# A change to a kernel

A Trainium2 kernel in Tile. Each change is traced through the code before it is run; then its result is given, and at the end why.

## The inputs

From the reference program:

~~~python
D_MODEL = 2048
BATCH = 1
SEQ = 1024
DEPTH = 1
DEC_BATCH = 1
DEC_SEQ = 512
PAST_LEN = 128
N_META = 16
MIX_WIDTH = D_MODEL
F_GROUPS = 4
F_GROUP_DIM = 128
F_WIDTH = F_GROUPS * F_GROUP_DIM
MLA_HEADS = 8
Q_LORA = 768
KV_LORA = 512
QK_NOPE = 128
QK_ROPE = 64
V_HEAD = 128
MLA_WIDTH = MLA_HEADS * V_HEAD
ROPE_THETA = 10000.0
DIFF_HEADS = 4
DIFF_QK = 64
DIFF_V = 2 * DIFF_QK
DIFF_WIDTH = DIFF_HEADS * DIFF_V
REL_BUCKETS = 32
REL_MAX_DIST = 128
Q_BLOCK = 128
NORM_EPS = 1e-6
IN_SIZES = [F_WIDTH, Q_LORA, KV_LORA, QK_ROPE,
            DIFF_HEADS * 2 * DIFF_QK, DIFF_HEADS * 2 * DIFF_QK, DIFF_WIDTH, MIX_WIDTH]
IN_WIDTH = sum(IN_SIZES)
IN_SPLITS = [int(v) for v in np.cumsum(IN_SIZES[:-1])]
kernel_name = 'hybrid_fnet_mla_diffattn_encoder'
_drawn_inputs = setup_inputs
def setup_inputs(seed: int = 0) -> dict:
    key = jax.random.key(seed)
    ks = jax.random.split(key, 20)
    nrm = jax.random.normal
    f32 = jnp.float32
    return {
        'x_prompt': nrm(ks[0], (BATCH, SEQ, D_MODEL), f32),
        'x_sample': nrm(ks[1], (DEC_BATCH, DEC_SEQ, D_MODEL), f32),
        'meta_tokens': nrm(ks[2], (N_META, D_MODEL), f32),
        'rel_bias': 0.1 * nrm(ks[3], (REL_BUCKETS, DIFF_HEADS), f32),
        'final_norm': 1.0 + 0.01 * nrm(ks[4], (D_MODEL,), f32),
        'norm_w': 1.0 + 0.01 * nrm(ks[5], (DEPTH, D_MODEL), f32),
        'w_in': nrm(ks[6], (DEPTH, D_MODEL, IN_WIDTH), f32) * D_MODEL ** -0.5,
        'w_fmix': nrm(ks[7], (DEPTH, F_GROUPS, F_GROUP_DIM, F_GROUP_DIM), f32) * F_GROUP_DIM ** -0.5,
        'q_norm': 1.0 + 0.01 * nrm(ks[8], (DEPTH, Q_LORA), f32),
        'w_uq': nrm(ks[9], (DEPTH, Q_LORA, MLA_HEADS * (QK_NOPE + QK_ROPE)), f32) * Q_LORA ** -0.5,
        'kv_norm': 1.0 + 0.01 * nrm(ks[10], (DEPTH, KV_LORA), f32),
        'w_ukv': nrm(ks[11], (DEPTH, KV_LORA, MLA_HEADS * (QK_NOPE + V_HEAD)), f32) * KV_LORA ** -0.5,
        'lam_q1': 0.1 * nrm(ks[12], (DEPTH, DIFF_QK), f32),
        'lam_k1': 0.1 * nrm(ks[13], (DEPTH, DIFF_QK), f32),
        'lam_q2': 0.1 * nrm(ks[14], (DEPTH, DIFF_QK), f32),
        'lam_k2': 0.1 * nrm(ks[15], (DEPTH, DIFF_QK), f32),
        'diff_norm': 1.0 + 0.01 * nrm(ks[16], (DEPTH, DIFF_V), f32),
        'w_o': nrm(ks[17], (DEPTH, MIX_WIDTH, D_MODEL), f32) * MIX_WIDTH ** -0.5,
    }
def setup_inputs(seed=0):
    import zlib
    import numpy as np
    out = dict(_drawn_inputs(seed))
    spreads = {}
    factors = {'rel_bias': 12.562,
     'final_norm': 187.014,
     'norm_w': 8.0,
     'q_norm': 28.314,
     'kv_norm': 30.299,
     'lam_q1': 3.529,
     'lam_q2': 200.0,
     'diff_norm': 200.0}
    for name, (base, spread) in spreads.items():
        noise = np.random.default_rng([zlib.crc32(name.encode()), seed]).standard_normal(out[name].shape)
        drawn = base * np.exp(spread * noise) if base else spread * noise
        out[name] = __import__('jax').numpy.asarray(drawn.astype(out[name].dtype))
    for name, factor in factors.items():
        out[name] = (out[name] * factor).astype(out[name].dtype)
    return out
~~~

## The kernel

This version passes the check below. Parts that the changes do not touch are left out, as marked.

~~~python
import math
from contextlib import ExitStack
import numpy as np
import concourse.bass as bass
from concourse import mybir
from concourse.masks import make_identity
F32 = mybir.dt.float32
F32R = mybir.dt.float32r
AF = mybir.ActivationFunctionType
ALU = mybir.AluOpType
AX = mybir.AxisListType
PSUM = bass.MemoryType.PSUM
DRAM = bass.MemoryType.DRAM
P = 128
D = 2048
NM = 16
KD = D // P
MLA_H = 8
DIFF_H = 4
MLA_SCALE = 1.0 / math.sqrt(192.0)
LAM_INIT = 0.2
NDELTA = 2064
DELTA0 = -1039
KINDS = [("cq", 6, False), ("ckv", 4, True), ("kr", 1, True), ("uf", 4, True),
# ... lines 25 to 30 left out
NBLK = _n
class Group:
    def __init__(self, i, s, nq, meta, chunk, nchunk, sc, fr, fch, fw, early, pebufs, btbufs):
        self.early = early
        self.pebufs, self.btbufs = pebufs, btbufs
# ... lines 36 to 41 left out
        self.fr, self.fch, self.fw = fr, fch, fw
        self.half = s // 2
G1 = Group(0, 1040, 1024, True, 126, 8, [(0, 0, 346), (512, 346, 346), (1024, 692, 348)], 105, 5, 260, 2, 5, 1)
G2 = Group(1, 528, 512, False, 124, 4, [(0, 0, 264), (512, 264, 264)], 89, 3, 264, 1, 5, 2)
class K:
    def __init__(self, tc, ins, outs):
        self.tc = tc
        self.nc = tc.nc
        self.ins = ins
        self.outs = outs
        self.scr = [{}, {}]
        self.uid = 0
# ... lines 54 to 56 left out
    def t(self, pool, shape, tag, dt=F32, bufs=None):
        kw = {} if bufs is None else {"bufs": bufs}
        return pool.tile(shape, dt, tag=tag, name=self.nm(tag), **kw)
    def split(self, hi, lo, src, scale=None):
        nc = self.nc
        if scale is None:
            nc.scalar.copy(hi, src)
            nc.vector.tensor_tensor(lo, src, hi.bitcast(F32), ALU.subtract)
        else:
            nc.scalar.activation(hi, src, AF.Copy, scale=scale)
            nc.vector.scalar_tensor_tensor(lo, src, scale, hi.bitcast(F32), ALU.mult, ALU.subtract)
    def rms_cols(self, sp, pp, acc, n, denom, eps):
        nc = self.nc
        ch = 104 if n == 1040 else 128
        m = n // ch
        ps = self.t(pp, [P, 512], "T")
        for c in range(m):
            nc.tensor.matmul(ps[0:ch, c:c + 1], acc[:, c * ch:(c + 1) * ch], self.ones, start=True, stop=True)
        v = self.t(sp, [P, 16], "rc", bufs=4)
        nc.vector.tensor_scalar(v[0:ch, 0:m], ps[0:ch, 0:m], 1.0 / denom, eps, ALU.mult, ALU.add)
        r = self.t(sp, [P, 16], "rc", bufs=4)
        nc.gpsimd.tensor_tensor(r[0:ch, 0:m], v[0:ch, 0:m], self.mhalf[0:ch, 0:m], ALU.pow)
        return r, ch, m
    def rms_rows(self, pp, cols, rb):
        nc = self.nc
        r, ch, m = cols
        for c0 in range(0, m, 4):
            k = min(4, m - c0)
            pb = self.t(pp, [P, 512], "T")
            for c in range(k):
                nc.tensor.transpose(pb[:, c * ch:(c + 1) * ch],
                                    r[0:ch, c0 + c:c0 + c + 1].broadcast_to([ch, P]), self.ident[0:ch, 0:ch])
            nc.scalar.copy(rb[:, c0 * ch:(c0 + k) * ch], pb[:, 0:k * ch])
# ... lines 90 to 111 left out
        ls = self.t(cp, [P, 2], "ls")
# ... lines 113 to 119 left out
    def scratch(self, dp):
        for g in (G1, G2):
# ... lines 122 to 132 left out
            for b in range(16):
                s["y", b] = self.t(dp, [P, g.nq], f"y{b}_{g.i}")
        self.bvec = self.t(dp, [DIFF_H, NDELTA], "bvec")
    def w_order(self):
        out = []
        def block(name, b, step, nk):
            return [(self.ins[name][b], k0, step) for k0 in range(0, nk, step)]
        for g in (G1, G2):
            ups = [p for b in range(12) for p in block("wuq", b, 3, 6)] + [p for b in range(16) for p in block("wukv", b, 4, 4)]
            first = [block("win", b, 4, KD) for b in range(g.early)]
            ins = [p for ps in zip(*first) for p in ps]
            ins += [p for b in range(g.early, NBLK) for p in block("win", b, 4, KD)]
            out += ins + ups
        for _ in range(3):
            out += [p for b in range(16) for p in block("wo", b, 4, KD)]
        return out
    def next_w(self):
        nc = self.nc
        while len(self.w_ready) < 3 and self.w_next < len(self.w_list):
            src, k0, n = self.w_list[self.w_next]
            self.w_next += 1
            wr = self.t(self.wp, [P, 4, P], "wr")
            wh = self.t(self.wp, [P, 4, P], "wh", F32R)
            wl = self.t(self.wp, [P, 4, P], "wl", F32R)
            nc.sync.dma_start(wr[:, 0:n, :], src[:, k0:k0 + n, :])
            self.split(wh[:, 0:n, :], wl[:, 0:n, :], wr[:, 0:n, :])
            self.w_ready.append((wh, wl, k0, n))
        return self.w_ready.pop(0)
    def piece(self, w, accs, xh, xl, off, nk):
        wh, wl, k0, n = w
        for kk in range(n):
            k = k0 + kk
            for ip, (ww, x) in enumerate(((wh, xh), (wh, xl), (wl, xh))):
                for ps, c, m in accs:
                    self.nc.tensor.matmul(ps, ww[:, kk, :], x[k][:, off + c:off + c + m],
                                          start=(k == 0 and ip == 0), stop=(k == nk - 1 and ip == 2))
            yield 3 * sum(m for _, _, m in accs) / 2400.0
    def accs(self, pp, n):
        cuts = [(0, 348), (348, 346), (694, 346)] if n == 1040 else [(c, 512) for c in range(0, n, 512)]
        return [(self.t(pp, [P, 512], "A")[:, 0:m], c, m) for c, m in cuts]
    def project(self, accs, xh, xl, off, nk, step):
        for _ in range(0, nk, step):
            yield from self.piece(self.next_w(), accs, xh, xl, off, nk)
    def evac(self, dst, lst, rb, off):
        nc = self.nc
        for ps, c, n in lst:
            nc.vector.tensor_tensor(dst[:, c:c + n], ps, rb[:, off + c:off + c + n], ALU.mult)
    def inproj_load(self, g, xp, sp, pp):
        nc = self.nc
        n = 1040 if g.meta else 512
        t0 = 0 if g.meta else 1040
        xh, xl = [None] * KD, [None] * KD
        for k in reversed(range(KD)):
            xh[k] = self.t(xp, [P, n], f"xh{k}", F32R, 1)
            xl[k] = self.t(xp, [P, n], f"xl{k}", F32R, 1)
        acc = self.t(sp, [P, n], "ssq", bufs=1)
        rb = self.t(sp, [P, n], "rb", bufs=1)
        firsts = [self.accs(pp, g.nq) for _ in range(g.early)]
        def load(k):
            xr = self.t(sp, [P, n], "stage")
            nc.sync.dma_start(xr, self.ins["xt"][k * P:(k + 1) * P, t0:t0 + n])
            self.split(xh[k], xl[k], xr, self.g_in[:, k:k + 1])
            if k == 0:
                nc.scalar.activation(acc, xr, AF.Square)
            else:
                sq = self.t(sp, [P, n], "tmp")
                nc.scalar.activation(sq, xr, AF.Square)
                (nc.vector if k % 2 else nc.gpsimd).tensor_tensor(acc, acc, sq, ALU.add)
        def run():
            for k0 in range(0, KD, 4):
                ws = []
                for k in range(k0, k0 + 4):
                    load(k)
                if g.meta:
                    ws = [self.next_w() for _ in range(g.early)]
                    its = [self.piece(w, f, xh, xl, NM, KD) for w, f in zip(ws, firsts)]
                    for costs in zip(*its):
                        yield sum(costs)
                else:
                    yield from self.piece(self.next_w(), firsts[0], xh, xl, 0, KD)
        return (xh, xl, rb, firsts, acc), run()
    def inproj(self, g, loaded, sp, pp, hook=None):
# ... lines 215 to 217 left out
        xh, xl, rb, firsts, acc = loaded
        later = []
        blocks = [(name, b, cnt, m) for name, cnt, m in KINDS for b in range(cnt)]
        waiting = [(blk, f) for blk, f in zip(blocks, firsts)]
        sacc = None
        def finish(blk, lst):
# ... lines 224 to 229 left out
            if name in ("cq", "ckv"):
# ... lines 231 to 238 left out
                if b == cnt - 1:
# ... lines 240 to 242 left out
                    def rows():
                        r2 = self.t(sp, [P, n], "rb2", bufs=1)
                        self.rms_rows(pp, cols[0], r2)
                        s["r", name] = self.t(self.dp, [P, nn], f"r{name}_{g.i}")
                        nc.sync.dma_start(s["r", name], r2[:, 0:nn])
                    later.append((3, rows))
            elif name == "gate":
                th = self.t(sp, [P, n], "tmp")
                nc.scalar.activation(th[:, 0:nn], st[:, 0:nn], AF.Tanh, scale=0.5)
                nc.vector.scalar_tensor_tensor(th[:, 0:nn], th[:, 0:nn], 1.0, st[:, 0:nn], ALU.add, ALU.mult)
                nc.sync.dma_start(s[name, b], th[:, 0:nn])
            elif name == "kr":
                rt = self.rope_tab(sp, nn, 0 if g.meta else NM)
                ro = self.rope(sp, st, nn, n, rt)
                nc.sync.dma_start(s[name, b], ro[:, 0:nn])
            else:
                nc.sync.dma_start(s[name, b], st[:, 0:nn])
        cols0 = self.rms_cols(sp, pp, acc, n, float(D), 1e-6)
        ready = False
        for blk in blocks[len(firsts):]:
            name, b, cnt, m = blk
            if name == "uf" and b == 0 and hook:
                later.append((1, hook))
            lst = self.accs(pp, n if m else g.nq)
            first = True
            for c in self.project(lst, xh, xl, NM if (g.meta and not m) else 0, KD, 4):
                yield c
                if not ready and not first:
                    self.rms_rows(pp, cols0, rb)
                    for w in waiting:
                        finish(*w)
                    ready = True
                first = False
            finish(blk, lst)
            for i, (d, f) in enumerate(later):
                if d == 1:
                    f()
            later = [(d - 1, f) for d, f in later if d > 1]
        while later:
            for d, f in later:
                if d == 1:
                    f()
            later = [(d - 1, f) for d, f in later if d > 1]
    def rope_tab(self, sp, n, pos0):
        tabs = []
        for j in range(2):
            tb = self.t(sp, [P, n], f"rope{j}", bufs=1)
            self.nc.sync.dma_start(tb, self.ins["rope"][:, j, pos0:pos0 + n])
            tabs.append(tb)
        return tabs
    def rope(self, sp, a, nn, n, tabs):
        nc = self.nc
        sw = self.t(sp, [P, n], "tmp")
        for i, j in enumerate((32, 0, 96, 64)):
            nc.scalar.copy(sw[32 * i:32 * i + 32, 0:nn], a[j:j + 32, 0:nn])
        nc.vector.tensor_tensor(sw[:, 0:nn], sw[:, 0:nn], tabs[1], ALU.mult)
        ro = self.t(sp, [P, n], "tmp")
        nc.vector.tensor_tensor(ro[:, 0:nn], a[:, 0:nn], tabs[0], ALU.mult)
        nc.vector.tensor_tensor(ro[:, 0:nn], ro[:, 0:nn], sw[:, 0:nn], ALU.add)
        return ro
    def upproj_load(self, g, name, xp, sp):
        nc = self.nc
        isq = name == "cq"
        kk, nn, gam = (6, g.nq, self.g_q) if isq else (4, 1040 if g.meta else 512, self.g_kv)
        hs, ls = [], []
        for k in range(kk):
            raw = self.t(sp, [P, nn], "stage")
            nc.sync.dma_start(raw, self.scr[g.i][name, k])
            hi = self.t(xp, [P, nn], f"uh{name}{k}", F32R, 1)
            lo = self.t(xp, [P, nn], f"ul{name}{k}", F32R, 1)
            self.split(hi, lo, raw, gam[:, k:k + 1])
            hs.append(hi)
            ls.append(lo)
        return hs, ls
    def upproj(self, g, name, loaded, sp, pp):
        nc = self.nc
        s = self.scr[g.i]
        isq = name == "cq"
        kk, nn = (6, g.nq) if isq else (4, 1040 if g.meta else 512)
        hs, ls = loaded
        rb = self.t(sp, [P, nn], "rb", bufs=1)
        nc.sync.dma_start(rb, s["r", name])
        if isq:
            tabs = self.rope_tab(sp, nn, NM)
        for b in range(12 if isq else 16):
            ws = [self.next_w() for _ in range(2 if isq else 1)]
            st = self.t(sp, [P, nn], "stage")
            for c, m in ([(0, 348), (348, 346), (694, 346)] if nn == 1040 else [(c, 512) for c in range(0, nn, 512)]):
                acc = [(self.t(pp, [P, 512], "A")[:, 0:m], c, m)]
                for w in ws:
                    yield from self.piece(w, acc, hs, ls, 0, kk)
                self.evac(st, acc, rb, 0)
            if not isq:
                nc.sync.dma_start(s["vm" if b % 2 else "kn", b // 2], st)
            elif b < 8:
                nc.sync.dma_start(s["qn", b], st)
            else:
                nc.sync.dma_start(s["qr", b - 8], self.rope(sp, st, nn, nn, tabs))
    def load_keys(self, dst, g, name, b, rows=None):
        nc = self.nc
        parts = [(0, 0, 0, 1040)] if g.meta else [(0, 0, 0, 16), (1, 16, 0, 512)]
# ... lines 344 to 350 left out
    def fourier(self, g, sp, pp, gap):
# ... lines 352 to 354 left out
        S = g.s
        R = g.fr * g.fch
# ... lines 357 to 359 left out
        cs = self.t(sp, [P, 2, P], "cs", bufs=1)
        nc.sync.dma_start(cs, self.ins["dft"])
        loads = []
        def load(gi):
            u = self.t(sp, [P, S], "fu")
            self.load_keys(u, g, "uf", gi)
            wm = self.t(sp, [P, P], "fw")
            nc.sync.dma_start(wm, self.ins["wfmix"][gi])
            gt = self.t(sp, [P, g.nq], "fg")
            nc.sync.dma_start(gt, s["gate", gi])
            loads.append((u, wm, gt))
        load(0)
        for j in range(2):
            tb = self.t(sp, [g.fr, g.fch, 2, h], f"ft{j}", F32R, 1)
            nc.gpsimd.dma_start(tb, ft[j])
            tabs.append(tb)
        yield gap
        def prep(gi):
            u, wm, gt = loads[gi]
            ab_ps = self.t(pp, [P, 512], "T")
            for j in range(2):
                nc.tensor.matmul(ab_ps[:, j * P:(j + 1) * P], cs[:, j, :], wm, start=True, stop=True)
            ab = self.t(sp, [P, 2, P], "fab")
            nc.scalar.activation(ab, ab_ps[:, 0:256].rearrange("p (a b) -> p a b", a=2), AF.Copy, scale=norm)
# ... lines 384 to 397 left out
            for j in range(2):
                zh = self.t(sp, [g.fr, g.fch, P], f"fzh{j}", F32R)
                zl = self.t(sp, [g.fr, g.fch, P], f"fzl{j}", F32R)
                for c0 in range(0, g.fch, 4):
                    k = min(4, g.fch - c0)
                    ps = self.t(pp, [P, 512], "T")
                    for c in range(k):
                        nc.tensor.matmul(ps[0:g.fr, c * P:(c + 1) * P], xs[j][:, (c0 + c) * g.fr:(c0 + c + 1) * g.fr],
                                         ab[:, j, :], start=True, stop=True)
                    self.split(zh[:, c0:c0 + k, :], zl[:, c0:c0 + k, :],
                               ps[0:g.fr, 0:k * P].rearrange("p (a b) -> p a b", a=k))
                    yield gap / 2
                zs.append((zh, zl))
            return zs, gt
        def post(gi, zs, gt):
            ys = [self.t(sp, [P, h], f"fy{j}", bufs=1) for j in range(2)]
            for q in range(0, h, g.fw):
                yp = self.t(pp, [P, 1536], "S")
                for j, (zh, zl) in enumerate(zs):
                    o = yp[:, 512 * j:512 * j + g.fw]
                    for c in range(g.fch):
                        for ip, (z, hl) in enumerate(((zh, 0), (zh, 1), (zl, 0))):
                            nc.tensor.matmul(o, z[:, c, :], tabs[j][:, c, hl, q:q + g.fw],
                                             start=(c == 0 and ip == 0), stop=(c == g.fch - 1 and ip == 2))
                    nc.scalar.copy(ys[j][:, q:q + g.fw], o)
                yield gap
            yt = self.t(sp, [P, g.nq], "fyt", bufs=1)
            n1 = h - NM + 1
            nc.vector.tensor_tensor(yt[:, 0:n1], ys[0][:, NM - 1:h], ys[1][:, NM - 1:h], ALU.subtract)
            nc.vector.tensor_tensor(yt[:, g.nq - 1:n1 - 1:-1], ys[0][:, 0:h - 1], ys[1][:, 0:h - 1], ALU.add)
            nc.vector.tensor_tensor(yt, yt, gt, ALU.mult)
            nc.sync.dma_start(s["y", gi], yt)
        cur = yield from prep(0)
        for gi in range(4):
            if gi < 3:
                load(gi + 1)
                nxt = yield from prep(gi + 1)
            yield from post(gi, *cur)
            cur = nxt
    def values(self, g, ap, pp, raw, gap):
        nc = self.nc
        v96 = self.t(ap, [P, 3, 32], "v96", bufs=1)
        nc.vector.tensor_copy(v96, raw[:, 0:32].unsqueeze(1).broadcast_to([P, 3, 32]))
        vh = self.t(ap, [g.kc, g.nkc, P], "vh", F32R)
        vl = self.t(ap, [g.kc, g.nkc, P], "vl", F32R)
        vt = self.t(ap, [96, P], "vt", F32R)
        for c0 in range(0, g.nkc, 4):
            ps = self.t(pp, [P, 4, P], "T")
            for c in range(4):
                a = 32 + (c0 + c) * g.kc
                nc.tensor.transpose(ps[0:g.kc, c, :], raw[:, a:a + g.kc], self.ident)
            self.split(vh[:, c0:c0 + 4, :], vl[:, c0:c0 + 4, :], ps[0:g.kc])
            yield gap
        ps = self.t(pp, [P, 4, P], "T")
        nc.tensor.transpose(ps[0:96, 0, :], v96.rearrange("p a b -> p (a b)"), self.ident)
        nc.scalar.copy(vt, ps[0:96, 0, :])
        nc.vector.tensor_tensor(vt[32:64], ps[32:64, 0, :], vt[32:64].bitcast(F32), ALU.subtract)
        yield gap
        return vh, vl, vt
# ... lines 457 to 467 left out
    def mla_ops(self, g, ap, pp):
        nc = self.nc
        s = self.scr[g.i]
        S = g.s
        st0 = {}
        def init():
            raw = self.t(ap, [P, S], "raw")
            self.load_keys(raw, g, "kr", 0)
            kr = self.t(ap, [P, S], "kr", F32R, 1)
            nc.scalar.copy(kr, raw)
            nc.vector.tensor_tensor(kr[64:128], raw[64:128], kr[64:128].bitcast(F32), ALU.subtract)
            st0["kr"] = kr
        def kload(h):
            raw = self.t(ap, [P, S], "raw")
            self.load_keys(raw, g, "kn", h)
            return raw
        def ksplit(raw):
            kh = self.t(ap, [P, S], "kh", F32R)
            kl = self.t(ap, [P, S], "kl", F32R)
            self.split(kh, kl, raw)
            return kh, kl
        def queries(h, q0):
            qraw = self.t(ap, [P, 2, 256], "qraw", bufs=1)
            nc.sync.dma_start(qraw[:, 0, :], s["qn", h][:, q0:q0 + 256])
            r0 = 64 * (h % 2)
            for j in range(2):
                nc.sync.dma_start(qraw[64 * j:64 * j + 64, 1, :], s["qr", h // 2][r0:r0 + 64, q0:q0 + 256])
            qh = self.t(ap, [P, 2, 256], "qh", F32R)
            ql = self.t(ap, [P, 2, 256], "ql", F32R)
            self.split(qh, ql, qraw)
            gt = self.t(ap, [P, 256], "gt")
            nc.sync.dma_start(gt, s["gate", 4 + h][:, q0:q0 + 256])
            return qh, ql, gt
        def scores(ks, q, q0, j, gap):
            kh, kl = ks
            qh, ql, _ = q
            kr = st0["kr"]
            sl = slice(j * P, (j + 1) * P)
            ps = self.t(pp, [P, 1536], "S")
            passes = [(qh[:, 0, sl], kh), (qh[:, 0, sl], kl), (ql[:, 0, sl], kh), (qh[:, 1, sl], kr), (ql[:, 1, sl], kr)]
            for ip, (qq, k) in enumerate(passes):
                for c, k0, n in g.sc:
                    nc.tensor.matmul(ps[:, c:c + n], qq, k[:, k0:k0 + n], start=(ip == 0), stop=(ip == 4))
            st = self.t(ap, [P, 5], "st", bufs=4)
            pe = self.t(ap, [P, S], "pe", bufs=4)
            self.scores_out(g, pe, ps, self.zero.broadcast_to([P, S]), st[:, 0:1], st[:, 4:5])
            nc.gpsimd.tensor_scalar(st[:, 1:2], st[:, 0:1], -MLA_SCALE, 0.0, ALU.mult, ALU.add)
            nc.scalar.activation(pe, pe, AF.Exp, bias=st[:, 1:2], scale=MLA_SCALE, accum_out=st[:, 2:3])
            nc.vector.reciprocal(st[:, 3:4], st[:, 2:3])
            p96 = self.t(ap, [P, 3, 32], "p96", bufs=4)
            nc.gpsimd.tensor_scalar(p96, pe[:, 0:32].unsqueeze(1).broadcast_to([P, 3, 32]),
                                    st[:, 3:4], 0.5, ALU.mult, ALU.mult)
            nc.gpsimd.tensor_scalar(pe[:, 32:S], pe[:, 32:S], st[:, 3:4], 0.5, ALU.mult, ALU.mult)
            yield gap
            return pe, p96
        def out(h, q0, o, q):
            yt = self.t(ap, [P, 256], "yt")
            nc.vector.tensor_tensor(yt, o, q[2], ALU.mult)
            nc.sync.dma_start(s["y", 4 + h][:, q0:q0 + 256], yt)
            return None
        def vload(h):
            raw = self.t(ap, [P, S], "raw")
            self.load_keys(raw, g, "vm", h)
            return raw
        return MLA_H, False, init, kload, ksplit, vload, queries, scores, out, None, None
    def diff_ops(self, g, ap, pp):
        nc = self.nc
        s = self.scr[g.i]
        S = g.s
        width = S + g.nq - P
        def init():
            pass
        def kload(h):
            bt = self.t(ap, [P, width], "bt", bufs=g.btbufs)
            base = self.bvec[h:h + 1, 0:1]
            src = bass.AP(base.tensor, base.offset - g.nq - 15 - DELTA0, [[1, P], [1, width]])
            nc.sync.dma_start(bt, src)
            raws = []
            for sub in range(2):
                raw = self.t(ap, [P, S], "raw")
                self.load_keys(raw, g, "kd", h, 64 * sub)
                raws.append(raw)
            return bt, raws
        def ksplit(kl):
            bt, raws = kl
            ks = []
            for sub in range(2):
                k2 = self.t(ap, [P, S], f"kd{sub}", F32R, 1)
                nc.scalar.copy(k2, raws[sub])
                nc.vector.tensor_tensor(k2[64:128], raws[sub][64:128], k2[64:128].bitcast(F32), ALU.subtract)
                ks.append(k2)
            return ks, bt
        def vload(h):
            raw = self.t(ap, [P, S], "raw")
            self.load_keys(raw, g, "vd", h)
            return raw
        def queries(h, q0):
            qraw = self.t(ap, [P, 2, 256], "qraw", bufs=1)
            for sub in range(2):
                for j in range(2):
                    nc.sync.dma_start(qraw[64 * j:64 * j + 64, sub, :],
                                      s["qd", h][64 * sub:64 * sub + 64, q0:q0 + 256])
            qh = self.t(ap, [P, 2, 256], "qh", F32R)
            ql = self.t(ap, [P, 2, 256], "ql", F32R)
            self.split(qh, ql, qraw[:, :, ::-1])
            gt = self.t(ap, [P, 256], "gt")
            nc.sync.dma_start(gt, s["gate", 12 + h][:, q0:q0 + 256])
            return qh, ql, gt
        def scores(kk, q, q0, j, gap):
            ks, bt = kk
            qh, ql, _ = q
# ... lines 579 to 603 left out
            return pes[1], p96
        def out(h, q0, o, q):
            sq = self.t(ap, [P, 256], "sq", bufs=1)
            nc.scalar.activation(sq, o, AF.Square)
# ... lines 608 to 610 left out
        def out2(a):
            h, q0, sq, og = a
            return h, q0, og, self.rms_cols(ap, pp, sq, 256, 128.0, 1e-5)
        def out3(a):
            h, q0, og, cols = a
            rb = self.t(ap, [P, 256], "rbd", bufs=1)
            self.rms_rows(pp, cols, rb)
            yt = self.t(ap, [P, 256], "yt")
            nc.vector.tensor_tensor(yt[:, ::-1], og, rb, ALU.mult)
            nc.sync.dma_start(s["y", 12 + h][:, q0:q0 + 256], yt)
        return DIFF_H, True, init, kload, ksplit, vload, queries, scores, out, out2, out3
    def attention(self, g, ap, pp, ops, gap):
        nc = self.nc
        heads, late, init, kload, ksplit, vload, queries, scores, out, out2, out3 = ops
        units = [(h, q0) for h in range(heads) for q0 in range(0, g.nq, 256)]
        per = g.nq // 256
        init()
        kraw = kload(0)
        ks = ksplit(kraw)
        v = yield from self.values(g, ap, pp, vload(0), gap)
        q = queries(*units[0])
        ph = pl = pt = None
        pend = None
        o2 = o3 = None
        def transposes(pn, j):
            for c0 in range(0, g.nkc, 4):
                ps = self.t(pp, [P, 4, P], "T")
                for c in range(4):
                    a = 32 + (c0 + c) * g.kc
                    nc.tensor.transpose(ps[0:g.kc, c, :], pn[0][:, a:a + g.kc], self.ident)
                sl = slice(j * P, (j + 1) * P)
                self.split(ph[:, c0:c0 + 4, sl], pl[:, c0:c0 + 4, sl], ps[0:g.kc])
        def tails(pns):
            ps = self.t(pp, [P, 4, P], "T")
            for j in range(2):
                nc.tensor.transpose(ps[0:96, j, :], pns[j][1].rearrange("p a b -> p (a b)"), self.ident)
            pt2 = pt.rearrange("p (a b) -> p a b", a=2)
            nc.scalar.copy(pt2, ps[0:96, 0:2, :])
            nc.vector.tensor_tensor(pt2[64:96], ps[64:96, 0:2, :], pt2[64:96].bitcast(F32), ALU.subtract)
        def weighted(v, o):
            vh, vl, vt = v
            for c in range(g.nkc):
                nc.tensor.matmul(o, vh[:, c, :], ph[:, c, :], start=(c == 0), stop=False)
                nc.tensor.matmul(o, vh[:, c, :], pl[:, c, :], start=False, stop=False)
                nc.tensor.matmul(o, vl[:, c, :], ph[:, c, :], start=False, stop=False)
            nc.tensor.matmul(o, vt, pt, start=False, stop=True)
        def finish(pend):
            nonlocal o2
            o = self.t(pp, [P, 512], "V")[:, 0:256]
            weighted(pend["v"], o)
            r = out(pend["h"], pend["q0"], o, pend["q"])
            if out2:
                o2 = r
        for iu, (h, q0) in enumerate(units + [(None, None)]):
            last = h is None
            pns = []
            for j in range(2):
                if not last:
                    pns.append((yield from scores(ks, q, q0, j, gap)))
                    if j == 1 and (iu + 1) % per == 0 and iu + 1 < len(units):
                        if late:
                            kraw = kload(h + 1)
                        nks = ksplit(kraw)
                if j == 0 and o3:
                    out3(o3)
                    o3 = None
                if j == 0 and pend:
                    transposes(pend["pn"], 1)
                    yield gap
                    tails(pend["pns"])
                    yield gap
                    if last:
                        finish(pend)
                        yield gap
                if j == 1:
                    if pend and not last:
                        finish(pend)
                        yield gap
                    if not last:
                        ph = self.t(ap, [g.kc, g.nkc, 256], "ph", F32R, 1)
                        pl = self.t(ap, [g.kc, g.nkc, 256], "pl", F32R, 1)
                        pt = self.t(ap, [96, 256], "pt", F32R, 1)
                        transposes(pns[0], 0)
                        yield gap
                    if o2:
                        o3 = out2(o2)
                        o2 = None
                    if last and o3:
                        yield 2 * gap
                        out3(o3)
                if j == 0 and not last and iu % per == per - 2 and iu + 2 < len(units):
                    nv = yield from self.values(g, ap, pp, vload(h + 1), gap / 2)
                    if not late:
                        kraw = kload(h + 1)
                if j == 0 and iu + 1 < len(units):
                    nq = queries(*units[iu + 1])
            if not last:
                pend = {"pn": pns[1], "pns": pns, "h": h, "q0": q0, "q": q, "v": v}
                if iu + 1 < len(units):
                    q = nq
                    if (iu + 1) % per == 0:
                        ks, v = nks, nv
    def bias_vectors(self, sp, pp):
        nc = self.nc
        rb = self.t(sp, [32, DIFF_H], "relb", bufs=1)
        nc.sync.dma_start(rb, self.ins["relb"])
        for c in range(4):
            oh = self.t(sp, [32, 516], "oh")
            nc.sync.dma_start(oh, self.ins["onehot"][:, c * 516:(c + 1) * 516])
            st = self.t(sp, [DIFF_H, 516], "bv")
            for c2 in range(2):
                ps = self.t(pp, [P, 512], "T")
                nc.tensor.matmul(ps[0:DIFF_H, 0:258], rb, oh[:, c2 * 258:(c2 + 1) * 258], start=True, stop=True)
                nc.scalar.copy(st[:, c2 * 258:(c2 + 1) * 258], ps[0:DIFF_H, 0:258])
            nc.sync.dma_start(self.bvec[:, c * 516:(c + 1) * 516], st)
    def outproj_load(self, g, c0, yp, sp):
        nc = self.nc
        yh = [self.t(yp, [P, 512], f"yh{e}", F32R, 1) for e in range(16)]
        yl = [self.t(yp, [P, 512], f"yl{e}", F32R, 1) for e in range(16)]
        for e in range(16):
            raw = self.t(sp, [P, 512], "stage")
            nc.sync.dma_start(raw, self.scr[g.i]["y", e][:, c0:c0 + 512])
            self.split(yh[e], yl[e], raw)
        return yh, yl
    def outproj(self, g, c0, loaded, rp, sp, pp):
        nc = self.nc
        x0 = NM + c0 if g.meta else 1040
        yh, yl = loaded
        ssq = self.t(sp, [P, 512], "ssq", bufs=1)
        res = []
        for d in range(16):
            r = self.t(rp, [P, 512], f"res{d}", bufs=1)
            nc.sync.dma_start(r, self.ins["xt"][d * P:(d + 1) * P, x0:x0 + 512])
            acc = self.accs(pp, 512)
            yield from self.project(acc, yh, yl, 0, KD, 4)
            nc.vector.tensor_tensor(r, r, acc[0][0], ALU.add)
            if d == 0:
                nc.scalar.activation(ssq, r, AF.Square)
            else:
                sq = self.t(sp, [P, 512], "tmp")
                nc.scalar.activation(sq, r, AF.Square)
                nc.vector.tensor_tensor(ssq, ssq, sq, ALU.add)
            nc.scalar.activation(r, r, AF.Copy, scale=self.g_out[:, d:d + 1])
            res.append(r)
        return res, ssq
    def outproj_end(self, g, c0, done, sp, pp):
        nc = self.nc
        res, ssq = done
        cols = self.rms_cols(sp, pp, ssq, 512, float(D), 1e-6)
        yield 0.0
        rb = self.t(sp, [P, 512], "rb", bufs=1)
        self.rms_rows(pp, cols, rb)
        for d in range(16):
            eng = nc.gpsimd if d % 3 == 1 else nc.vector
            eng.tensor_tensor(res[d], res[d], rb, ALU.mult)
            nc.sync.dma_start(self.outs[g.i][d * P:(d + 1) * P, c0:c0 + 512], res[d])
    def run(self):
        with self.tc.manual_schedule(engines={mybir.EngineType.PE}):
            self.run_all()
    def run_all(self):
        tc = self.tc
        def pool(name, bufs=2, right=False, **kw):
            if right:
                kw["side"] = "right"
            return tc.tile_pool(name=name, bufs=bufs, reuse_waits="tile", **kw)
        def drain(gen):
            for _ in gen:
                pass
        self.w_list, self.w_next, self.w_ready = self.w_order(), 0, []
        with ExitStack() as es:
            self.dp = es.enter_context(tc.tile_pool(name="dram", bufs=1, space=DRAM))
            self.consts(es.enter_context(pool("const", 1)))
            self.scratch(self.dp)
            self.wp = es.enter_context(pool("w", 3, True))
            with tc.tile_pool(name="ps1", bufs=6, space=PSUM) as pa, tc.tile_pool(name="ps1t", bufs=2, space=PSUM) as pt:
                pp = Both(pa, pt)
                with pool("s1", 2, True) as sp, pool("x1", 1, True) as xp:
                    ld, gen = self.inproj_load(G1, xp, sp, pp)
                    drain(gen)
                    drain(self.inproj(G1, ld, sp, pp, lambda: self.bias_vectors(sp, pp)))
            ps = es.enter_context(tc.tile_pool(name="ps2", bufs=1, space=PSUM))
            pst = es.enter_context(tc.tile_pool(name="ps2t", bufs=2, space=PSUM))
            pp = Both(ps, pst)
            pa = Both(es.enter_context(tc.tile_pool(name="ps2a", bufs=2, space=PSUM)), pst)
            sp = es.enter_context(pool("s2", 2, True))
            attend = lambda g, ops, ap, gap: self.attention(g, ap, pp, ops(g, ap, pp), gap)
            with pool("x2", 1, True) as xp:
                with pool("s1b", 2, True) as s1:
                    for name in ("cq", "ckv"):
                        with pool("x1" + name, 1, True) as xq:
                            drain(self.upproj(G1, name, self.upproj_load(G1, name, xq, s1), s1, pa))
                ld, gen = self.inproj_load(G2, xp, sp, pa)
                fill = Chain([gen, self.inproj(G2, ld, sp, pa)])
                with pool("d1", 2) as ap:
                    fill.merge(attend(G1, self.diff_ops, ap, GAPS[0]))
                with pool("f1", 2) as ap:
                    fill.merge(self.fourier(G1, ap, pp, GAPS[1]))
                with pool("m1", 2) as ap:
                    fill.merge(attend(G1, self.mla_ops, ap, GAPS[2]))
                fill.rest()
            with pool("x2q", 1, True) as xq:
                uq = self.upproj_load(G2, "cq", xq, sp)
                uk = self.upproj_load(G2, "ckv", xq, sp)
                fill = Chain([self.upproj(G2, "cq", uq, sp, pa), self.upproj(G2, "ckv", uk, sp, pa)])
                with pool("d2", 2) as ap:
                    fill.merge(attend(G2, self.diff_ops, ap, GAPS[3]))
                with pool("f2", 2) as ap:
                    fill.merge(self.fourier(G2, ap, pp, GAPS[4]))
                fill.rest()
            with pool("y", 1, True) as yp:
                y0 = self.outproj_load(G1, 0, yp, sp)
                fill = Chain([self.outproj(G1, 0, y0, yp, sp, pa)])
                with pool("m2", 2) as ap:
                    fill.merge(attend(G2, self.mla_ops, ap, GAPS[5]))
                with pool("yl", 1) as yp2:
                    y1 = self.outproj_load(G1, 512, yp2, sp)
                    fill.rest()
                    e0 = self.outproj_end(G1, 0, fill.value, sp, pa)
                    y2 = self.outproj_load(G2, 0, yp, sp)
                    gen = Chain([self.outproj(G1, 512, y1, yp, sp, pa)])
                    gen.some(2.0)
                    drain(e0)
                    gen.rest()
                    e1 = self.outproj_end(G1, 512, gen.value, sp, pa)
                    gen = Chain([self.outproj(G2, 0, y2, yp, sp, pa)])
                    gen.some(2.0)
                    drain(e1)
                    gen.rest()
                    drain(self.outproj_end(G2, 0, gen.value, sp, pa))
GAPS = (1.45, 2.0, 0.9, 1.0, 2.0, 1.0)
class Both:
    def __init__(self, a, b):
        self.a, self.b = a, b
    def tile(self, shape, dt, tag, name, **kw):
        return (self.b if tag == "T" else self.a).tile(shape, dt, tag=tag, name=name, **kw)
class Chain:
    def __init__(self, gens):
        self.gens = list(gens)
        self.debt = 0.0
        self.value = None
    def some(self, t):
        self.debt += t
        while self.debt > 0 and self.gens:
            try:
                self.debt -= next(self.gens[0])
            except StopIteration as e:
                self.value = e.value
                self.gens.pop(0)
    def merge(self, gen):
        for gap in gen:
            self.some(gap)
    def rest(self):
        while self.gens:
            self.some(1.0)
        self.debt = 0.0
# ... lines 866 to 869 left out
    hi = r.view(np.float32)
# ... lines 871 to 903 left out
    meta, xp, xs = (np.asarray(i[k]) for k in ("meta_tokens", "x_prompt", "x_sample"))
# ... lines 905 to 926 left out
def build(shapes):
# ... lines 928 to 930 left out
    ins = {k: nc.dram_tensor(f"in_{k}_dram", s, F32, kind="ExternalInput").ap() for k, s in shapes.items()}
    outs = [nc.dram_tensor(f"out_{n}_dram", s, F32, kind="ExternalOutput").ap()
# ... lines 933 to 943 left out
~~~

## The check

Each version is built for the chip and then run in the instruction-level simulator with its race detector on. The run must end, and the outputs must be finite and agree with the reference within bounds. A version can fail by a data race, a semaphore race, a deadlock, NaN or inf, wrong values, a read of memory that it has not written, or a refusal by the build. The simulator fills memory that was never written with NaN and refuses most reads of bytes that still belong to an earlier tile. Tile gives a tile its slot at its first write; tiles of one tag take their slots in the order in which the code first writes them, while other ready work may be reordered; a deadlock over slots is found when the kernel is built. The race detector takes semaphore waits and drains, with what follows from them, as order. Queue order serves between TensorE's matmuls and transposes, except in the row-tile case below; on another engine it does not order a compute instruction's write after an earlier compute instruction's read, whatever the distance. It also counts as data races, when nothing orders them, two engines on one PSUM bank and 32-partition quadrant, reads included; two matmuls from different row tiles of one tiling mode into one bank and quadrant; and two Pool instructions in which different Q7 cores both read or both write the same 16 partitions, the cores being counted from each operand's start partition. A wait on an engine's compute instruction covers its earlier compute instructions. Most reads of SBUF or PSUM bytes last written under another tensor's name are refused, padding included.

## Change 1, to the kernel above

~~~diff
--- before.py
+++ after.py
@@ -146,7 +146,7 @@
         for _ in range(3):
             out += [p for b in range(16) for p in block("wo", b, 4, KD)]
         return out
-    def next_w(self):
+    def fetch_w(self):
         nc = self.nc
         while len(self.w_ready) < 3 and self.w_next < len(self.w_list):
             src, k0, n = self.w_list[self.w_next]
@@ -157,6 +157,8 @@
             nc.sync.dma_start(wr[:, 0:n, :], src[:, k0:k0 + n, :])
             self.split(wh[:, 0:n, :], wl[:, 0:n, :], wr[:, 0:n, :])
             self.w_ready.append((wh, wl, k0, n))
+    def next_w(self):
+        self.fetch_w()
         return self.w_ready.pop(0)
     def piece(self, w, accs, xh, xl, off, nk):
         wh, wl, k0, n = w
@@ -259,10 +261,11 @@
                 nc.sync.dma_start(s[name, b], st[:, 0:nn])
         cols0 = self.rms_cols(sp, pp, acc, n, float(D), 1e-6)
         ready = False
+        hooked = None
         for blk in blocks[len(firsts):]:
             name, b, cnt, m = blk
             if name == "uf" and b == 0 and hook:
-                later.append((1, hook))
+                hooked = hook()
             lst = self.accs(pp, n if m else g.nq)
             first = True
             for c in self.project(lst, xh, xl, NM if (g.meta and not m) else 0, KD, 4):
@@ -274,7 +277,9 @@
                     ready = True
                 first = False
             finish(blk, lst)
-            for i, (d, f) in enumerate(later):
+            if hooked:
+                next(hooked, None)
+            for d, f in later:
                 if d == 1:
                     f()
             later = [(d - 1, f) for d, f in later if d > 1]
@@ -300,19 +305,19 @@
         nc.vector.tensor_tensor(ro[:, 0:nn], a[:, 0:nn], tabs[0], ALU.mult)
         nc.vector.tensor_tensor(ro[:, 0:nn], ro[:, 0:nn], sw[:, 0:nn], ALU.add)
         return ro
-    def upproj_load(self, g, name, xp, sp):
+    def upproj_load(self, g, name, xps, sp):
         nc = self.nc
         isq = name == "cq"
         kk, nn, gam = (6, g.nq, self.g_q) if isq else (4, 1040 if g.meta else 512, self.g_kv)
-        hs, ls = [], []
+        hs, ls = [None] * kk, [None] * kk
+        for k in reversed(range(kk)):
+            xp = xps[min(k // 3, len(xps) - 1)]
+            hs[k] = self.t(xp, [P, nn], f"uh{name}{k}", F32R, 1)
+            ls[k] = self.t(xp, [P, nn], f"ul{name}{k}", F32R, 1)
         for k in range(kk):
             raw = self.t(sp, [P, nn], "stage")
             nc.sync.dma_start(raw, self.scr[g.i][name, k])
-            hi = self.t(xp, [P, nn], f"uh{name}{k}", F32R, 1)
-            lo = self.t(xp, [P, nn], f"ul{name}{k}", F32R, 1)
-            self.split(hi, lo, raw, gam[:, k:k + 1])
-            hs.append(hi)
-            ls.append(lo)
+            self.split(hs[k], ls[k], raw, gam[:, k:k + 1])
         return hs, ls
     def upproj(self, g, name, loaded, sp, pp):
         nc = self.nc
@@ -373,7 +378,7 @@
             tb = self.t(sp, [g.fr, g.fch, 2, h], f"ft{j}", F32R, 1)
             nc.gpsimd.dma_start(tb, ft[j])
             tabs.append(tb)
-        yield gap
+        yield START
         def prep(gi):
             u, wm, gt = loads[gi]
             ab_ps = self.t(pp, [P, 512], "T")
@@ -419,7 +424,8 @@
                         for ip, (z, hl) in enumerate(((zh, 0), (zh, 1), (zl, 0))):
                             nc.tensor.matmul(o, z[:, c, :], tabs[j][:, c, hl, q:q + g.fw],
                                              start=(c == 0 and ip == 0), stop=(c == g.fch - 1 and ip == 2))
-                    nc.scalar.copy(ys[j][:, q:q + g.fw], o)
+                for j in range(2):
+                    nc.scalar.copy(ys[j][:, q:q + g.fw], yp[:, 512 * j:512 * j + g.fw])
                 yield gap
             yt = self.t(sp, [P, g.nq], "fyt", bufs=1)
             n1 = h - NM + 1
@@ -624,11 +630,14 @@
         heads, late, init, kload, ksplit, vload, queries, scores, out, out2, out3 = ops
         units = [(h, q0) for h in range(heads) for q0 in range(0, g.nq, 256)]
         per = g.nq // 256
+        gs, gt, gp = gap
         init()
+        vraw = vload(0)
         kraw = kload(0)
         ks = ksplit(kraw)
-        v = yield from self.values(g, ap, pp, vload(0), gap)
         q = queries(*units[0])
+        yield START
+        v = yield from self.values(g, ap, pp, vraw, gt)
         ph = pl = pt = None
         pend = None
         o2 = o3 = None
@@ -666,42 +675,45 @@
             pns = []
             for j in range(2):
                 if not last:
-                    pns.append((yield from scores(ks, q, q0, j, gap)))
+                    pns.append((yield from scores(ks, q, q0, j, gs)))
                     if j == 1 and (iu + 1) % per == 0 and iu + 1 < len(units):
                         if late:
                             kraw = kload(h + 1)
                         nks = ksplit(kraw)
-                if j == 0 and o3:
-                    out3(o3)
-                    o3 = None
                 if j == 0 and pend:
                     transposes(pend["pn"], 1)
-                    yield gap
+                    yield gt
                     tails(pend["pns"])
-                    yield gap
+                    if o3:
+                        out3(o3)
+                        o3 = None
+                    yield gp
                     if last:
                         finish(pend)
-                        yield gap
+                        yield gp
                 if j == 1:
                     if pend and not last:
                         finish(pend)
-                        yield gap
+                        yield gp
                     if not last:
                         ph = self.t(ap, [g.kc, g.nkc, 256], "ph", F32R, 1)
                         pl = self.t(ap, [g.kc, g.nkc, 256], "pl", F32R, 1)
                         pt = self.t(ap, [96, 256], "pt", F32R, 1)
                         transposes(pns[0], 0)
-                        yield gap
+                        yield gt
                     if o2:
                         o3 = out2(o2)
                         o2 = None
                     if last and o3:
-                        yield 2 * gap
+                        yield 3.0
                         out3(o3)
-                if j == 0 and not last and iu % per == per - 2 and iu + 2 < len(units):
-                    nv = yield from self.values(g, ap, pp, vload(h + 1), gap / 2)
-                    if not late:
-                        kraw = kload(h + 1)
+                if j == 0 and not last and iu + per < len(units):
+                    if iu % per == per - 2:
+                        vraw = vload(h + 1)
+                    if iu % per == per - 1:
+                        nv = yield from self.values(g, ap, pp, vraw, gt)
+                        if not late:
+                            kraw = kload(h + 1)
                 if j == 0 and iu + 1 < len(units):
                     nq = queries(*units[iu + 1])
             if not last:
@@ -714,15 +726,18 @@
         nc = self.nc
         rb = self.t(sp, [32, DIFF_H], "relb", bufs=1)
         nc.sync.dma_start(rb, self.ins["relb"])
-        for c in range(4):
-            oh = self.t(sp, [32, 516], "oh")
-            nc.sync.dma_start(oh, self.ins["onehot"][:, c * 516:(c + 1) * 516])
-            st = self.t(sp, [DIFF_H, 516], "bv")
-            for c2 in range(2):
-                ps = self.t(pp, [P, 512], "T")
-                nc.tensor.matmul(ps[0:DIFF_H, 0:258], rb, oh[:, c2 * 258:(c2 + 1) * 258], start=True, stop=True)
-                nc.scalar.copy(st[:, c2 * 258:(c2 + 1) * 258], ps[0:DIFF_H, 0:258])
-            nc.sync.dma_start(self.bvec[:, c * 516:(c + 1) * 516], st)
+        oh = self.t(sp, [32, NDELTA], "oh", bufs=1)
+        nc.sync.dma_start(oh, self.ins["onehot"])
+        def run():
+            st = self.t(sp, [DIFF_H, NDELTA], "oh", bufs=1)
+            for c in range(0, NDELTA, 516):
+                for c2 in (c, c + 258):
+                    ps = self.t(pp, [P, 512], "T")
+                    nc.tensor.matmul(ps[0:DIFF_H, 0:258], rb, oh[:, c2:c2 + 258], start=True, stop=True)
+                    nc.scalar.copy(st[:, c2:c2 + 258], ps[0:DIFF_H, 0:258])
+                    yield
+            nc.sync.dma_start(self.bvec, st)
+        return run()
     def outproj_load(self, g, c0, yp, sp):
         nc = self.nc
         yh = [self.t(yp, [P, 512], f"yh{e}", F32R, 1) for e in range(16)]
@@ -756,14 +771,16 @@
     def outproj_end(self, g, c0, done, sp, pp):
         nc = self.nc
         res, ssq = done
+        yield 4.0
         cols = self.rms_cols(sp, pp, ssq, 512, float(D), 1e-6)
-        yield 0.0
+        yield 3.0
         rb = self.t(sp, [P, 512], "rb", bufs=1)
         self.rms_rows(pp, cols, rb)
         for d in range(16):
             eng = nc.gpsimd if d % 3 == 1 else nc.vector
             eng.tensor_tensor(res[d], res[d], rb, ALU.mult)
             nc.sync.dma_start(self.outs[g.i][d * P:(d + 1) * P, c0:c0 + 512], res[d])
+            yield 2.0
     def run(self):
         with self.tc.manual_schedule(engines={mybir.EngineType.PE}):
             self.run_all()
@@ -777,7 +794,7 @@
             for _ in gen:
                 pass
         self.w_list, self.w_next, self.w_ready = self.w_order(), 0, []
-        with ExitStack() as es:
+        with ExitStack() as es, ExitStack() as es2:
             self.dp = es.enter_context(tc.tile_pool(name="dram", bufs=1, space=DRAM))
             self.consts(es.enter_context(pool("const", 1)))
             self.scratch(self.dp)
@@ -785,6 +802,7 @@
             with tc.tile_pool(name="ps1", bufs=6, space=PSUM) as pa, tc.tile_pool(name="ps1t", bufs=2, space=PSUM) as pt:
                 pp = Both(pa, pt)
                 with pool("s1", 2, True) as sp, pool("x1", 1, True) as xp:
+                    self.fetch_w()
                     ld, gen = self.inproj_load(G1, xp, sp, pp)
                     drain(gen)
                     drain(self.inproj(G1, ld, sp, pp, lambda: self.bias_vectors(sp, pp)))
@@ -795,10 +813,14 @@
             sp = es.enter_context(pool("s2", 2, True))
             attend = lambda g, ops, ap, gap: self.attention(g, ap, pp, ops(g, ap, pp), gap)
             with pool("x2", 1, True) as xp:
-                with pool("s1b", 2, True) as s1:
-                    for name in ("cq", "ckv"):
-                        with pool("x1" + name, 1, True) as xq:
-                            drain(self.upproj(G1, name, self.upproj_load(G1, name, xq, s1), s1, pa))
+                with pool("s1b", 2) as s1:
+                    with pool("x1k", 1, True) as xk:
+                        with pool("x1q", 1, True) as xq:
+                            uq = self.upproj_load(G1, "cq", [xq], s1)
+                            drain(self.upproj(G1, "cq", uq, s1, pa))
+                        with pool("x1k3", 1, True) as xk3:
+                            uk = self.upproj_load(G1, "ckv", [xk, xk3], s1)
+                            drain(self.upproj(G1, "ckv", uk, s1, pa))
                 ld, gen = self.inproj_load(G2, xp, sp, pa)
                 fill = Chain([gen, self.inproj(G2, ld, sp, pa)])
                 with pool("d1", 2) as ap:
@@ -807,37 +829,37 @@
                     fill.merge(self.fourier(G1, ap, pp, GAPS[1]))
                 with pool("m1", 2) as ap:
                     fill.merge(attend(G1, self.mla_ops, ap, GAPS[2]))
+                xq = es2.enter_context(pool("x2q", 1))
+                uq = self.upproj_load(G2, "cq", [xq], sp)
+                uk = self.upproj_load(G2, "ckv", [xq], sp)
                 fill.rest()
-            with pool("x2q", 1, True) as xq:
-                uq = self.upproj_load(G2, "cq", xq, sp)
-                uk = self.upproj_load(G2, "ckv", xq, sp)
-                fill = Chain([self.upproj(G2, "cq", uq, sp, pa), self.upproj(G2, "ckv", uk, sp, pa)])
-                with pool("d2", 2) as ap:
-                    fill.merge(attend(G2, self.diff_ops, ap, GAPS[3]))
-                with pool("f2", 2) as ap:
-                    fill.merge(self.fourier(G2, ap, pp, GAPS[4]))
-                fill.rest()
+            fill = Chain([self.upproj(G2, "cq", uq, sp, pa), self.upproj(G2, "ckv", uk, sp, pa)])
+            with pool("d2", 2) as ap:
+                fill.merge(attend(G2, self.diff_ops, ap, GAPS[3]))
+            fill.rest()
+            es2.close()
             with pool("y", 1, True) as yp:
                 y0 = self.outproj_load(G1, 0, yp, sp)
                 fill = Chain([self.outproj(G1, 0, y0, yp, sp, pa)])
+                with pool("f2", 2) as ap:
+                    fill.merge(self.fourier(G2, ap, pp, GAPS[4]))
                 with pool("m2", 2) as ap:
                     fill.merge(attend(G2, self.mla_ops, ap, GAPS[5]))
                 with pool("yl", 1) as yp2:
                     y1 = self.outproj_load(G1, 512, yp2, sp)
                     fill.rest()
-                    e0 = self.outproj_end(G1, 0, fill.value, sp, pa)
+                    end = self.outproj_end(G1, 0, fill.value, sp, pa)
                     y2 = self.outproj_load(G2, 0, yp, sp)
-                    gen = Chain([self.outproj(G1, 512, y1, yp, sp, pa)])
-                    gen.some(2.0)
-                    drain(e0)
-                    gen.rest()
-                    e1 = self.outproj_end(G1, 512, gen.value, sp, pa)
-                    gen = Chain([self.outproj(G2, 0, y2, yp, sp, pa)])
-                    gen.some(2.0)
-                    drain(e1)
-                    gen.rest()
-                    drain(self.outproj_end(G2, 0, gen.value, sp, pa))
-GAPS = (1.45, 2.0, 0.9, 1.0, 2.0, 1.0)
+                    fill = Chain([self.outproj(G1, 512, y1, yp, sp, pa)])
+                    fill.merge(end)
+                    fill.rest()
+                    end = self.outproj_end(G1, 512, fill.value, sp, pa)
+                    fill = Chain([self.outproj(G2, 0, y2, yp, sp, pa)])
+                    fill.merge(end)
+                    fill.rest()
+                    drain(self.outproj_end(G2, 0, fill.value, sp, pa))
+START = 12.0
+GAPS = ((2.0, 1.5, 0.8), 2.0, (1.2, 1.6, 0.8), (1.5, 1.2, 0.8), 2.0, (1.2, 1.2, 0.8))
 class Both:
     def __init__(self, a, b):
         self.a, self.b = a, b
~~~

### Trace

1. Hunks in order.
 - `fetch_w` is split out of `next_w`, with one early call in the "ps1" phase. It touches tags wr, wh, wl.
 - `inproj`: the hook now returns a generator, advanced once per block.
 - `upproj_load`: takes a list of pools, and allocates uh/ul tiles in reverse order before the loop.
 - `fourier`: `yield START`, and the two S-tile copies moved after both matmul groups.
 - `attention`: gap triple, V load earlier (tag raw), `values` one unit later, `out3` later.
 - `bias_vectors`: one `oh` tile and one `st` tile of NDELTA columns, both tag "oh" with bufs=1.
 - `outproj_end`: more yields.
 - `run_all`: pool sides and order, x2q, f2 moved under y, merged ends, GAPS.

2. `fetch_w`. The while loop stops at three ready entries, with wr/wh/wl at three slots. An early call makes three pieces, and the later `next_w` finds `len(self.w_ready) < 3` false and pops the first. The list order is unaltered, so each piece still meets its block.

3. Hook timing. KINDS starts cq 6, ckv 4, kr 1, uf 4, and early is 2 for G1. `hooked = hook()` runs at the first uf block: it writes `relb` and `oh` by DMA and creates the generator. `next(hooked, None)` then runs after every `finish(blk, lst)` from uf0 on. IN_SIZES gives 43 blocks, so 32 calls remain, and nine are enough for the eight yields plus the final DMA. The call count is adequate.

4. `bias_vectors` slots. The lines are `oh = self.t(sp, [32, NDELTA], "oh", bufs=1)` and `st = self.t(sp, [DIFF_H, NDELTA], "oh", bufs=1)`. The helper passes `tag=tag`, and only the name differs. So both tiles share one slot of 2064*4 = 8256 bytes. `oh` takes it at the `onehot` DMA. `st` takes it at its first write, the copy `nc.scalar.copy(st[:, c2:c2 + 258], ...)` of trip 0. Is `oh` finished by then?

5. The loop by hand.
 - Trip 0 (c2=0): a T tile A, a matmul reading `oh[:, 0:258]`, then the copy A to `st[:, 0:258]`. That copy needs the slot, which is released only after the last reader of `oh`.
 - Trip 1 (c2=258): T tile B, matmul reading `oh[:, 258:516]`, copy to `st`.
 - Trip 2 (c2=516): another T tile, matmul reading `oh[:, 516:774]`.
 - Trip 7 (c2=1806): the matmul reads `oh[:, 1806:2064]`. This is the last reader.
 So the copy of trip 0 must wait for the matmul of trip 7.

6. Can the matmul of trip 7 run with no copy done? Its eight outputs need eight T tiles. T goes through `Both` to "ps1t", with `bufs=2`. Tile A cannot be freed before copy 0, and B cannot be freed before copy 1, which also writes `st`. At trip 2 no T slot is left, so that matmul waits for copy 0. Copy 0 waits for `oh`'s release, which waits for matmul 7, which stands behind matmul 2 on TensorE. The ring is closed.

7. Could something break the ring? `manual_schedule(engines={mybir.EngineType.PE})` keeps TensorE in code order, but even free reordering would not supply eight T slots from two. `st` uses partitions 0 to 3, and `oh` uses 0 to 31, so their bytes overlap. The pool "s1" has default bufs 2, but both requests override it with 1. The old code used separate tags "oh" and "bv", so its output tile never waited for its input's slot. Other T users, such as the `rows` closures in `later`, only take slots and give none to this chain. Nothing printed closes the suspicion: the cycle is independent of timing.

8. `upproj_load`. For cq, `min(k // 3, 0)` is 0 for all six; for ckv, k=0..2 go to "x1k" and k=3 to "x1k3". Slots come at first writes in the loop, so the reversed `tile()` calls alter no data order. "s1b" on the left closes before "d1" opens.

9. G2 `upproj_load` before `fill.rest()`. It reads the `cq`/`ckv` scratch. Are these blocks written in code by then? A block costs 16*0.64 = 10.24, so ten cost about 102 after the load. "m1" alone yields at least `gs` twice, `gt` twice and `gp` twice per unit, some 7 over 32 units, well above that; "d1" and "f1" come before. The scratch writes precede the reads.

10. `attention` raw tiles. The diff start makes V raw, then two K raws with two slots. The third waits for whichever slot is freed first: V's, after the `values` transposes and the copy into v96, or the first K raw's, after its split in `ksplit`. `ksplit` issues no TensorE work, so those transposes do not stand behind K's split. In the steady state V is loaded at unit per-2, consumed at per-1, and K is loaded after. No ring shows in the printed lines. `diff_ops.scores` is partly left out and is not used here.

11. `fourier` copies: both accumulation groups sit in separate banks (columns 0 and 512) of one S tile, and both copies follow. f2 moves beside y, where m2 already fits. From the printed tags m2 is near 60 KB and f2 near 42 KB, plus a few left-out tiles.

12. `outproj_end` merge. The new `res0` DMA is coded before the old `res0` multiply, but its consuming add comes after 16 yields (10.24). The end emits `rms_cols` after about 4.0, `rms_rows` and the first multiply after about 7.0. TensorE's order places them before anything that depends on the new `res0`. The old `ssq` is read before the new one's first Square. This closes.

13. Weighing: the only fault found is the shared "oh" slot, and it is certain on every schedule. The forecast is that the build finds a slot deadlock: the first copy into `st` waits for `oh`'s last matmul, which cannot obtain its PSUM slot until copies into `st` are done.

Verdict before the run: it deadlocks (chance of passing: 4 in 100).

### Result

The version deadlocked.

~~~text
DeadlockException: Deadlock detected!
Tile oh_477_2366 (needed by I-2369, InstTensorCopy from kernel.py::737) is waiting for a slot of tag 'oh' of pool 's1' (bufs=1); all of that tag's slots are held by oh_460_2188.
Tile T_517_2744 (needed by I-2745, InstMatmult from kernel.py::736) is waiting for a slot of tag 'T' of pool 'ps1t' (bufs=2); all of that tag's slots are held by T_478_2367, T_500_2565.
Tile wh_525_2793 (needed by I-2796, InstTensorCopy from kernel.py::63) is waiting for a slot of tag 'wh' of pool 'w' (bufs=3); all of that tag's slots are held by wh_511_2656, wh_514_2698, wh_522_2751.
Tile wr_538_2929 (needed by I-2932, InstDMACopy from kernel.py::157) is waiting for a slot of tag 'wr' of pool 'w' (bufs=3); all of that tag's slots are held by wr_524_2792, wr_527_2834, wr_530_2876.
If the tiles on a line above must be live at the same time, raise bufs= for their tag or give some of them another tag.
  line 962, in kernel: nc = build({k: v.shape for k, v in arrays.items()})
  line 956, in build: with _tile.TileContext(nc, schedule_with_timeline_sim=True) as tc:
~~~

## Trying a fix

Steps 4 to 7 found this fault. The message agrees: `oh_477_2366` waits for `oh_460_2188`, while T tiles 478 and 500 hold both slots of 'ps1t'. The wh and wr lines likely follow. Results must reach storage without waiting for that slot; reusing consumed columns costs no space.

~~~diff
--- before.py
+++ after.py
@@ -730,5 +730,5 @@
         nc.sync.dma_start(oh, self.ins["onehot"])
         def run():
-            st = self.t(sp, [DIFF_H, NDELTA], "oh", bufs=1)
+            st = oh[0:DIFF_H, :]
             for c in range(0, NDELTA, 516):
                 for c2 in (c, c + 258):
~~~

With `st` a view of `oh`, no second tile asks for the slot. Each copy writes only the 258 columns its own matmul has just read, so no later matmul meets altered data, and two T slots suffice. All 2064 columns are written before the store. Pool size stays as it was, which a separate 8256-byte tag would not ensure. The remaining risk is a hidden fault in the moved pools, the early V load or left-out lines. Chance of passing: 82 in 100.

The patched version passed the check.

The run confirms that the ring over the slot is gone. The patched version was not run on a chip. It cures the fault: `st` now names rows 0 to 3 of `oh`, so no second tile asks for the slot. What it gives up is a separate output tile; `oh` stays held until the `bvec` store. A tag of its own for `st` was another place to mend. No run tested the moved pools or the early V load alone.

## Why change 1 failed

The check's text gives the rule that a tile takes its slot at its first write, and the message shows that a slot still held blocks that write. Two requests under one tag with `bufs=1` are therefore ordered one after the other, whatever their names. Before the change, the separate tags "oh" and "bv" kept the output's first write from waiting for the input's slot.

On a chip. The build stops while the instructions are being ordered, so no program exists and nothing reaches a chip.

The trace in hindsight. The forecast was right, and by the real cause. Steps 4 to 6 decided it.

Step 9 is false in "ten cost about 102 after the load": `inproj` starts at `blocks[len(firsts):]` and early is 1 for G2, so nine blocks follow the load, 9 × 10.24 = 92.16. The conclusion of that step stands.

Step 9 leans on the partly left-out `finish`, step 10 sets aside the left-out part of `diff_ops`, and step 11's sums omit left-out tiles. The patched version keeps those changes, so its pass settles the doubts of steps 8 to 12 for this check as a whole, though no run tested one of those hunks alone. No second fault showed.

To carry over. When a change puts an input and an output tile under one tag with `bufs=1`, check whether the output's first write comes before the input's last read, and whether the reads from there on can all run before that write. Anything that makes one of them wait for the write closes the ring; here it was the two T slots of PSUM.
